# A change to a kernel

A Trainium2 kernel in raw Bass. Each change is traced through the code before it is run; then its result is given, and at the end why.

## The inputs

From the reference program:

~~~python
D_MODEL = 1024
BATCH = 1
SEQ = 512
DEPTH = 1
CHUNK = 64
Q_BLOCK = 128
ROPE_THETA = 500000.0
EPS = 1e-6
NEG = -1e30
MLA_HEADS = 8
MLA_Q_LORA = 384
MLA_KV_LORA = 256
MLA_NOPE = 64
MLA_ROPE = 32
MLA_V = 64
DSA_HEADS = 8
DSA_HEAD_DIM = 64
DSA_ROT = DSA_HEAD_DIM // 4
IDX_HEADS = 8
IDX_DIM = 64
IDX_ROT = IDX_DIM // 4
DSA_TOPK_MAX = 256
N_GROUPS = 8
EXPERTS_PER_GROUP = 4
N_EXPERTS = N_GROUPS * EXPERTS_PER_GROUP
EXPERT_FF = 256
TOPK_IN_GROUP = 2
IN_SIZES = (
    MLA_Q_LORA,
    MLA_KV_LORA,
    MLA_ROPE,
    DSA_HEADS * DSA_HEAD_DIM,
    DSA_HEADS * DSA_HEAD_DIM,
    DSA_HEADS * DSA_HEAD_DIM,
    IDX_HEADS * IDX_DIM,
    IDX_DIM,
    IDX_HEADS,
    D_MODEL,
    D_MODEL,
)
IN_WIDTH = sum(IN_SIZES)
MEM_LEN = 256
HEAD_DIM = 64
SB_HEADS = 8
SB_WIDTH = SB_HEADS * HEAD_DIM
DIL_CONFIG = ((128, 1), (512, 4), (2048, 16))
N_DIL_GROUPS = 3
DIL_HEADS_PER_GROUP = 4
DIL_HEADS = N_DIL_GROUPS * DIL_HEADS_PER_GROUP
DIL_WIDTH = DIL_HEADS * HEAD_DIM
def setup_inputs(seed=0):
    out = dict(first_inputs(seed))
    for name, value in second_inputs(seed + 1).items():
        if name != "x":
            out[name + "_2"] = value
    return out
def setup_inputs(seed=0):
    import zlib
    import numpy as np
    out = dict(_drawn_inputs(seed))
    spreads = {}
    factors = {'mla_q_norm_g': 4.127,
     'mla_kv_norm_g': 3.608,
     'b_router_group': 4.617,
     'b_router_expert': 5.729,
     'g_mix_2': 5.387,
     'g_mem_2': 8.0,
     'g_q_dil_2': 8.0,
     'g_k_dil_2': 8.0,
     'g_q_mem_2': 8.0,
     'g_k_mem_2': 8.0,
     'b_gate_2': 8.0,
     'g_ffn_2': 41.086}
    for name, (base, spread) in spreads.items():
        noise = np.random.default_rng([zlib.crc32(name.encode()), seed]).standard_normal(out[name].shape)
        drawn = base * np.exp(spread * noise) if base else spread * noise
        out[name] = __import__('jax').numpy.asarray(drawn.astype(out[name].dtype))
    for name, factor in factors.items():
        out[name] = (out[name] * factor).astype(out[name].dtype)
    return out
~~~

## The kernel

This version passes the check below. Parts that the changes do not touch are left out, as marked.

~~~python
from contextlib import ExitStack
import numpy as np
import concourse.bass as bass
from concourse import mybir
F32 = mybir.dt.float32
F32R = mybir.dt.float32r
U32 = mybir.dt.uint32
I32 = mybir.dt.int32
ALU = mybir.AluOpType
ACT = mybir.ActivationFunctionType
AX = mybir.AxisListType
EPS = 1e-6
NEG = -1e30
CONST = {}
# ... lines 15 to 71 left out
def lay(i):
# ... lines 73 to 75 left out
    def flat(*parts):
        return [np.ascontiguousarray(p).reshape(-1) for p in parts]
# ... lines 78 to 133 left out
        self.sem, self.value, self.base = sem, base, base
    def __call__(self, count):
        return self.sem, self.base + count
    def up(self, by):
        self.value += by
        return self.sem, by
class Own:
    def __init__(self, sem):
        self.sem, self.n = sem, 0
# ... lines 143 to 148 left out
def span(k, w=128):
    return slice(w * k, w * k + w)
def program(nc, d, out, sizes):
    ctx = ExitStack()
    with ctx:
# ... lines 154 to 163 left out
        def sem(name, new=False):
# ... lines 165 to 174 left out
        def sems(names, new=False):
            return [sem(n, new) for n in names.split()]
        bank = [ctx.enter_context(nc.psum_tensor(f"bank{k}", [128, 512], F32))[:, :] for k in range(8)]
        C = sb("C", [128, NCONST], ctx)
# ... lines 179 to 181 left out
        cc = lambda n: C[:, CONST[n][0]:CONST[n][0] + CONST[n][1]]
        gg = lambda n: G[:, GAIN[n][0]:GAIN[n][0] + GAIN[n][1]]
        ident = cc("ident")
        vs, as_ = Own(sem("dve_step").sem), Own(sem("act_step").sem)
        in_x, in_c, in_g = sems("in_x in_c in_g")
        n_sq, n_var, n_root, n_rows, n_turn, n_keptA, n_keptV = sems("n_sq n_var n_root n_rows n_turn n_keptA n_keptV")
# ... lines 188 to 231 left out
        def warm(e, times, bk, w=512):
            for _ in range(times):
                e.matmul(bank[bk][:, 0:w], ident, C[:, 0:w], start=True, stop=True)
        class Norm:
# ... lines 236 to 259 left out
            def act_keep(self, e):
                for k in range(0, 8, 2):
                    e.wait_ge(*n_turn(8 * self.turn + k + 1))
                    e.activation(self.dst[:, k, :], bank[k], ACT.Copy, scale=self.gain[:, k:k + 1]).then_inc(*n_keptA.up(1))
            def dve_keep(self, e):
                for k in range(1, 8, 2):
                    e.wait_ge(*n_turn(8 * self.turn + k + 1))
                    e.tensor_scalar(self.dst[:, k, :], bank[k], self.gain[:, k:k + 1], None, ALU.mult).then_inc(*n_keptV.up(1))
# ... lines 268 to 288 left out
        class Attention:
            def __init__(self, c, tag, banks, blocks, heads, q, k, v, keys, bias, scale, width, P, PT, ON, oT):
# ... lines 291 to 293 left out
                self.NM, self.RS, self.RI = (sb(n + tag, [128, self.n], c) for n in ("NM", "RS", "RI"))
                self.MX = None if bias else sb("MX" + tag, [128, self.n], c)
                (self.scored, self.reduced, self.powered, self.turned, self.keptA, self.keptV, self.valued,
                 self.normed, self.flipped, self.stored) = sems(" ".join(
# ... lines 298 to 304 left out
            def pe(self, e, step):
# ... lines 306 to 314 left out
                if 0 <= n < self.n:
# ... lines 316 to 318 left out
                    if h == 0 and i >= 2:
                        e.wait_ge(*self.stored(i - 1))
# ... lines 321 to 325 left out
                if 0 <= n < self.n:
                    i, h = self.unit(n)
                    e.wait_ge(*self.powered(n + 1))
# ... lines 329 to 334 left out
                if n < self.n:
                    i, h = self.unit(n)
                    if n:
                        e.wait_ge(*(self.reduced if self.bias else self.powered)(n))
                    e.matmul(self.banks[0][:, 0:self.keys(i)], self.q(i, h), self.k(i, h), start=True, stop=True).then_inc(*self.scored.up(1))
            def dve(self, e, step):
                n = step - 6
                if 0 <= n < self.n:
                    i, h = self.unit(n)
                    if h == self.heads - 1:
# ... lines 345 to 351 left out
                        e.tensor_tensor(v3(self.ON[i % len(self.ON)]), v3(self.banks[2 + i % 2]),
                                        self.RI[:, s].unsqueeze(2).to_broadcast([128, self.heads, self.width]), ALU.mult).then_inc(*self.normed.up(1))
# ... lines 354 to 362 left out
                if 0 <= n < self.n:
# ... lines 364 to 366 left out
                    if self.bias:
                        if n >= len(self.P):
                            e.wait_ge(*self.turned(n - len(self.P) + 1))
                        e.tensor_tensor_reduce(self.P[n % len(self.P)][:, 0:kn], self.banks[0][:, 0:kn], self.bias(i, h), -self.scale, 3e38,
                                               ALU.add, ALU.min, self.NM[:, n:n + 1]).then_inc(*self.reduced.up(1))
                    else:
                        k = vs(e.tensor_reduce(self.MX[:, n:n + 1], self.banks[0][:, 0:kn], AX.X, ALU.max))
                        e.wait_ge(vs.sem, k)
                        e.tensor_scalar(self.NM[:, n:n + 1], self.MX[:, n:n + 1], -self.scale, None, ALU.mult).then_inc(*self.reduced.up(1))
            def act(self, e, step):
# ... lines 377 to 391 left out
                if 0 <= n < self.n:
# ... lines 393 to 398 left out
                    e.activation(p, p if self.bias else self.banks[0][:, 0:kn], ACT.Exp, bias=self.NM[:, n:n + 1],
                                 scale=-1.0 if self.bias else self.scale, accum_out=self.RS[:, n:n + 1]).then_inc(*self.powered.up(1))
            def store(self, e, i, bk):
                kk = self.heads * self.width // 128
                e.activation(self.oT[:, :, span(self.rows(i))], bk[:, 0:128 * kk].rearrange("p (k t) -> p k t", k=kk), ACT.Copy).then_inc(*self.stored.up(1))
            def steps(self):
                return self.n + 7
        with ExitStack() as c0:
# ... lines 407 to 410 left out
            with ExitStack() as c1:
                norm = Norm(c1, "mix", 0, 0, None, "mix")
                t_hi, t_lo = sems("t_hi t_lo")
                with nc.Block() as block:
# ... lines 415 to 431 left out
                    def _(e):
# ... lines 433 to 435 left out
                        for k in range(8):
                            e.wait_ge(*t_hi(k + 1))
                            e.scalar_tensor_tensor(r(HTl[:, k, :]), bank[k], norm.gain[:, k:k + 1], HTh[:, k, :], ALU.mult, ALU.subtract).then_inc(*t_lo.up(1))
# ... lines 439 to 442 left out
            with ExitStack() as c1:
# ... lines 444 to 463 left out
                r_prod, r_out, r_sq, r_var, r_root, r_work, r_turn, r_keep = sems("r_prod r_out r_sq r_var r_root r_work r_turn r_keep")
                i_logit, i_relu, i_sum = sems("i_logit i_relu i_sum")
                q_hi, q_lo, b_odd = sems("q_hi q_lo b_odd")
# ... lines 467 to 486 left out
                def dve_quarter(e, t, j):
                    raw, hi, lo = quarter(t, j)
                    e.wait_ge(*q_hi(4 * t + j + 1))
                    e.tensor_tensor(r(lo), raw, hi, ALU.subtract).then_inc(*q_lo.up(1))
# ... lines 491 to 713 left out
                att_a = Attention(c1, "a", bank[4:8], 4, 8, lambda i, h: qaT[:, h, span(last(i))], lambda i, h: kaT[:, h, 0:seen(i)],
                                  lambda i, h, j: va[:, j, span(h, 64)], seen,
                                  lambda i, h: cc("ba")[:, 512 - seen(i):512], float(96 ** -0.5), 64, Pa, PTa, [ckvT[:, 1, :]], oTa)
                att_a.rows = att_b.rows = last
                with nc.Block() as block:
# ... lines 719 to 723 left out
                    def _(e):
                        for step in range(att_b.steps()):
                            att_b.pe(e, step)
                            if step < 5:
                                warm(e, 1, 3)
# ... lines 729 to 741 left out
            class Gates:
                def __init__(self, c, tag, tiles, out_tiles, branches, width, bias, x_in):
# ... lines 744 to 753 left out
                    (self.w_hi, self.w_lo, self.gated, self.sig, self.projected, self.mul, self.y_sum, self.y_hi, self.y_lo,
                     self.x_mm, self.x_add, self.p_hi, self.p_lo, self.o_hi, self.o_lo) = sems(" ".join(n + tag for n in (
# ... lines 756 to 783 left out
                def dve_split(self, e, n):
                    t, w, hi, lo = self.parts(n)
                    e.wait_ge(*self.w_hi(n + 1))
                    e.tensor_tensor(r(lo), weight(t)[:, 0:w], hi, ALU.subtract).then_inc(*self.w_lo.up(1))
                    if n < 8:
                        tb, raw, hi, lo = self.branch_part(n)
                        e.wait_ge(*self.p_hi(n + 1))
                        e.tensor_tensor(r(lo), raw, hi, ALU.subtract).then_inc(*self.p_lo.up(1))
# ... lines 792 to 804 left out
                def pe(self, e):
                    warm(e, 5, 7)
# ... lines 807 to 873 left out
                def dve(self, e):
                    self.dve_split(e, 0)
                    for b, (oT, kk, where) in enumerate(self.branches):
                        e.wait_ge(*self.o_hi(b + 1))
                        e.tensor_tensor(r(oT[1]), oT[0], self.OH[b], ALU.subtract).then_inc(*self.o_lo.up(1))
                    self.dve_split(e, 1)
                    for m in range(8):
# ... lines 881 to 896 left out
                        e.tensor_tensor(r(self.YL[:, m, :]), g[0], self.YH[:, m, :], ALU.subtract).then_inc(*self.y_lo.up(1))
# ... lines 898 to 902 left out
            with ExitStack() as c1:
                ZR = sb("ZR", [128, 257], c1)
                zeros, hs_zero = sems("zeros hs_zero")
                g1 = Gates(c1, "1", lambda m: 10 + m, (18, 19), [((oTa, oTal), 4, lambda m: (10 + m, 2048)), ((oTb, oTbl), 4, lambda m: (10 + m, 2560))], 256, None,
                           x_in=32)
                with nc.Block() as block:
# ... lines 909 to 912 left out
                    def _(e):
# ... lines 914 to 919 left out
                        e.wait_ge(*g1.gated(16))
# ... lines 921 to 923 left out
                    block.tensor(g1.pe)
                    block.scalar(g1.act)
                    block.vector(g1.dve)
# ... lines 927 to 942 left out
        with ExitStack() as c0:
# ... lines 944 to 961 left out
            (m_hturn, m_hxh, m_hxl, m_uph, m_upl, m_dnh, m_dnl, m_up, m_silu, m_hn, m_turn, m_hhh, m_hhl, m_down, m_out, m_add) = sems(
# ... lines 963 to 972 left out
            def dve_up(e, n):
                for half_ in range(2):
                    c = span(half_, 2048)
                    e.wait_ge(*m_uph(2 * n + half_ + 1))
                    e.tensor_tensor(r(UP[n % 3][1][:, c]), UP[n % 3][0][:, c], UH[n % 2][:, c], ALU.subtract).then_inc(*m_upl.up(1))
# ... lines 978 to 1007 left out
            me_in, k_sq, k_var, k_root, k_rows, k_turn, k_kept, kv_mm, kv_out, kv_done = sems(
                "me_in k_sq k_var k_root k_rows k_turn k_kept kv_mm kv_out kv_done")
            with ExitStack() as c1:
# ... lines 1011 to 1026 left out
                e_logit, e_off, e_exp, e_off2, e_exp2, e_count, e_group, e_slot = sems("e_logit e_off e_exp e_off2 e_exp2 e_count e_group e_slot")
# ... lines 1028 to 1030 left out
                with nc.Block() as block:
# ... lines 1032 to 1048 left out
                    def _(e):
                        warm(e, 8, 7)
# ... lines 1051 to 1057 left out
                        for k in range(8):
                            for b in range(2):
                                if k == 0:
                                    e.wait_ge(*k_rows(b + 1))
                                i = e.transpose(bank[2 + k // 2][:, 256 * (k % 2) + 128 * b:256 * (k % 2) + 128 * b + 128], ME[:, b, span(k)], ident)
                            if k % 2:
                                i.then_inc(*k_turn.up(1))
                            if k == 3:
                                e.wait_ge(*e_group(1))
                                e.matmul(bank[1][:, 0:32], cc("before"), GO.rearrange("p b g -> p (b g)"), start=True, stop=True)
                                i = e.matmul(bank[1][:, 32:64], cc("ones"), GO.rearrange("p b g -> p (b g)"), start=True, stop=True)
# ... lines 1069 to 1098 left out
                    def _(e):
# ... lines 1100 to 1107 left out
                        vs(e.tensor_scalar(G8, cc("iota")[:, 0:8], 128.0, None, ALU.mult))
                        vs(e.tensor_scalar(GX, cc("iota")[:, 0:8], 128.0, -128.0 * (NT - 1), ALU.mult, ALU.add))
                        vs(e.tensor_scalar(T3, cc("iota")[:, 0:3], 128.0, 128.0, ALU.mult, ALU.add))
# ... lines 1111 to 1124 left out
                        e.tensor_tensor(EX, LG[:, :, 0:8], g8[:, :, 0:1].to_broadcast([128, 4, 8]), ALU.subtract).then_inc(*e_off.up(1))
# ... lines 1126 to 1129 left out
                        e.tensor_tensor(GO, cc("iota")[:, 0:8].unsqueeze(1).to_broadcast([128, 4, 8]), f8[:, :, 0:1].to_broadcast([128, 4, 8]),
# ... lines 1131 to 1135 left out
                        vs(e.reciprocal(s1[:, 1, :], s1[:, 0, :]))
# ... lines 1137 to 1141 left out
                        e.tensor_tensor(s1[:, 2, :], g2[:, :, 1], g2[:, :, 0], ALU.subtract).then_inc(*e_off2.up(1))
# ... lines 1143 to 1146 left out
                        io = cc("iota")[:, 0:32].unsqueeze(1).to_broadcast([128, 4, 32])
# ... lines 1148 to 1159 left out
                        f = vs(e.reciprocal(s1[:, 4, :], s1[:, 4, :]))
# ... lines 1161 to 1176 left out
                        k = vs(e.tensor_tensor(T8, EN, TL, ALU.subtract))
                        vs(e.tensor_tensor(RG, RK[:, 0:4, :], G8.unsqueeze(1).to_broadcast([128, 4, 8]), ALU.add))
                        e.wait_ge(vs.sem, k)
                        k = vs(e.scalar_tensor_tensor(T8, T8, 128.0, GX, ALU.mult, ALU.subtract))
# ... lines 1181 to 1190 left out
                        then(e.tensor_tensor(GT, EN.unsqueeze(1).to_broadcast([128, NO, 8]),
                                             col(cc("iota")[:, 0:NO]).to_broadcast([128, NO, 8]), ALU.is_le))
                        then(e.tensor_reduce(GI, GT, AX.X, ALU.add))
                        then(e.tensor_scalar(GI, GI, 512.0, None, ALU.mult))
                        then(e.tensor_tensor(IF, cc("rows").unsqueeze(1).to_broadcast([128, NO, 4]), col(GI).to_broadcast([128, NO, 4]), ALU.add))
# ... lines 1196 to 1207 left out
            yg_in = sems("yg_in0 yg_in1 yg_in2 yg_in3", True)
            FREE[18], FREE[19], FREE[20] = m_up(NU - 1), m_up(NU), m_down(NU)
            def pe_build(e, t, part):
# ... lines 1211 to 1215 left out
                for q in range(4):
                    i = e.transpose(bank[3][:, span(q)], HR(t)[:, span(4 * part + q)], ident)
# ... lines 1218 to 1224 left out
            def dve_build(e, t, part):
# ... lines 1226 to 1228 left out
                e.tensor_tensor(r(HXl[place(t) - 1][:, s, :]), bank[3].rearrange("p (a b) -> p a b", a=4), HXh[place(t) - 1][:, s, :], ALU.subtract).then_inc(*m_hxl.up(1))
# ... lines 1230 to 1234 left out
            f_gain, f_sq, f_var, f_root, f_fin, q_mm, q_keptA, q_keptV = sems("f_gain f_sq f_var f_root f_fin q_mm q_keptA q_keptV")
            h2_hi, h2_lo, qw_hi, qw_lo = sems("h2_hi h2_lo qw_hi qw_lo")
# ... lines 1237 to 1255 left out
            def dve_job(e, t, part):
                c = span(part, sizes[t] // 2)
                e.wait_ge(*jw_hi(2 * (t - 24) + part + 1))
                e.tensor_tensor(r(JW[t % 2][2][:, c]), JW[t % 2][0][:, c], JW[t % 2][1][:, c], ALU.subtract).then_inc(*jw_lo.up(1))
# ... lines 1260 to 1268 left out
            def dve_second(e, g):
                raw, hi, lo = SECOND[g]
                for n in range(2):
                    e.wait_ge(*qw_hi(2 * g + n + 1))
                    e.tensor_tensor(r(lo[:, span(n, 2048)]), raw[:, span(n, 2048)], hi[:, span(n, 2048)], ALU.subtract).then_inc(*qw_lo.up(1))
            def act_two_norms(e):
                e.activation(SLU[1][:, 0:1], cc("ones")[:, 0:1], ACT.Sqrt)
# ... lines 1276 to 1293 left out
            def dve_two_norms(e):
# ... lines 1295 to 1304 left out
                for k in range(8):
                    e.wait_ge(*h2_hi(k + 1))
                    e.scalar_tensor_tensor(r(HTl[:, k, :]), bank[k], norm2.gain[:, k:k + 1], HTh[:, k, :], ALU.mult, ALU.subtract).then_inc(*h2_lo.up(1))
                dve_second(e, 1)
                dve_second(e, 2)
            def pe_first_products(e):
                norm2.pe_turn(e)
                for u in range(8):
                    g, j = divmod(u, 4)
# ... lines 1314 to 1322 left out
                for u in range(8, 16):
                    g, tb = divmod(u, 4)
# ... lines 1325 to 1346 left out
            def dve_down(e, n):
                e.wait_ge(*m_dnh(n + 1))
                e.tensor_tensor(r(DN[n % 3][1]), DN[n % 3][0], DH[n % 2], ALU.subtract).then_inc(*m_dnl.up(1))
            with nc.Block() as block:
# ... lines 1351 to 1418 left out
                def _(e):
# ... lines 1420 to 1422 left out
                    for step in range(NU + 2):
# ... lines 1424 to 1439 left out
                        if 0 <= n < NU:
# ... lines 1441 to 1443 left out
                            for q in range(2):
                                i = e.transpose(bank[2][:, span(q)], HN[n % 2][:, span(q)], ident)
# ... lines 1446 to 1468 left out
                    warm(e, 6, 7)
# ... lines 1470 to 1472 left out
                def _(e):
# ... lines 1474 to 1505 left out
                    for u in range(0, 16, 2):
# ... lines 1507 to 1512 left out
                        dst, scale = second_out(u)
                        e.activation(dst, bank[u % 8], ACT.Copy, scale=scale).then_inc(*q_keptA.up(1))
                @block.vector
                def _(e):
# ... lines 1517 to 1519 left out
                    for step in range(NU + 2):
# ... lines 1521 to 1529 left out
                        if 0 <= n < NU:
                            e.wait_ge(*m_hhh(n + 1))
                            e.tensor_tensor(r(HHl[n % 3]), bank[2][:, 0:256], HHh[n % 3], ALU.subtract).then_inc(*m_hhl.up(1))
# ... lines 1533 to 1545 left out
                    for u in range(1, 16, 2):
# ... lines 1547 to 1552 left out
                        dst, scale = second_out(u)
                        e.tensor_scalar(dst, bank[u % 8], scale, None, ALU.mult).then_inc(*q_keptV.up(1))
        release()
        with ExitStack() as c0:
            oTs, oTsl = sb2("oTs", [128, 4, 512], c0)
            oTd_at = nc.sbuf_base
            oTd, oTdl = sb2("oTd", [128, 2, 512], c0)
# ... lines 1560 to 1566 left out
            def cols(a, g, b):
                if g == 0:
                    return a[:, span(b)]
                if g == 1:
                    return a.rearrange("p (t b) -> p b t", b=4)[:, b, :]
                return a.rearrange("p (l b r) -> p b r l", b=4, r=4)[:, b, :, :]
            def dve_squares(e, sq, ss, var, src, width, used, inc):
                if used[1]:
                    e.wait_ge(*used)
                k = vs(e.tensor_tensor(sq, src, src, ALU.mult))
# ... lines 1577 to 1580 left out
            def dve_headnorm(e, src, heads, width, o, var, t):
                dve_newton(e, o, var, t, True)
                return e.tensor_tensor(src, src, o.unsqueeze(2).to_broadcast([128, heads, width]), ALU.mult)
            with ExitStack() as c1:
# ... lines 1585 to 1594 left out
                SV = [sb(f"SV{n}", [128, 384], c1) for n in range(5)]
# ... lines 1596 to 1603 left out
                (s_score, s_mask, s_abs, s_keep, s_sum, s_power, s_turn, s_ptA, s_ptV, s_value, s_rows, s_flip, s_out) = sems(
                    "s_score s_mask s_abs s_keep s_sum s_power s_turn s_ptA s_ptV s_value s_rows s_flip s_out")
                j_sq, j_out, j_var, j_root, j_norm, j_turn, j_keep, j_cols, j_odd = sems("j_sq j_out j_var j_root j_norm j_turn j_keep j_cols j_odd")
# ... lines 1607 to 1610 left out
                s_odd, s_pad = sems("s_odd s_pad")
                def act_pad(e, i):
                    zero = cc("ba")[:, 0:1].unsqueeze(2).to_broadcast([128, 4, 128])
# ... lines 1614 to 1619 left out
                def pe_stick(e, step):
                    n = step - 8
                    if 0 <= n < 32 and n % 8 == 7:
                        i = n // 8
                        e.wait_ge(*s_rows(i + 1))
                        for j in range(4):
                            f = e.transpose(bank[2 + i % 2][:, span(j)], ON[:, span(j)], ident)
                        f.then_inc(*s_flip.up(1))
                    n = step - 7
                    if 0 <= n < 32:
                        i, h = divmod(n, 8)
# ... lines 1631 to 1637 left out
                    if 0 <= n < 32:
                        i, h = divmod(n, 8)
# ... lines 1640 to 1642 left out
                        for j in range(i + 1):
                            f = e.transpose(TB[n % 2][:, span(j)], Z[n % 6][:, span(j)], ident)
                        f.then_inc(*s_turn.up(1))
                    n = step
                    if n < 32:
                        i, h = divmod(n, 8)
# ... lines 1649 to 1656 left out
                def act_stick(e, step):
# ... lines 1658 to 1683 left out
                    if 0 <= n < 32:
# ... lines 1685 to 1693 left out
                        e.activation(a, a, ACT.Ln, bias=1.0).then_inc(*s_keep.up(1))
                def dve_stick(e, step):
                    n = step - 1
                    if 0 <= n < 32:
# ... lines 1698 to 1701 left out
                        e.tensor_tensor(Z[n % 6][:, 0:kn], bank[0][:, 0:kn], cc("bs")[:, 512 - kn:512], ALU.add).then_inc(*s_mask.up(1))
# ... lines 1703 to 1710 left out
                    if 0 <= n < 32:
# ... lines 1712 to 1720 left out
                        e.tensor_tensor(z, z, p, ALU.subtract).then_inc(*s_sum.up(1))
                def job(u):
                    if u < 16:
                        return 24 + u // 4, 384, lambda x, k: x[:, k, span(u % 4)]
                    g, b = divmod(u - 16, 4)
                    return 28 + g, 256, lambda x, k: x[:, k, :] if g == 2 else cols(x[:, k, :], g, b)
                FREE[28] = FREE[29] = FREE[30] = j_mm(28)
                def pe_jobs(e, step):
# ... lines 1729 to 1747 left out
                    if 0 <= n < 16:
# ... lines 1749 to 1751 left out
                        for j in range(3):
                            i = e.transpose(bank[6][:, span(j)], SV[n % 5][:, span(j)], ident)
                        i.then_inc(*j_turn.up(1))
                def act_jobs(e, step):
# ... lines 1756 to 1764 left out
                    if 0 <= n < 16:
                        g, tb = divmod(n, 4)
                        dst, gain, j0 = (dqT, dkT)[g // 2], gg(("qd", "kd")[g // 2]), 3 * (g % 2)
                        e.wait_ge(*j_turn(n + 1))
                        if j0 == 0:
                            e.activation(dst[:, 0:3, span(tb)], bank[6][:, 0:384].rearrange("p (k t) -> p k t", k=3), ACT.Copy, scale=gain).then_inc(*j_keep.up(1))
                        else:
                            e.activation(dst[:, 3, span(tb)], bank[6][:, 0:128], ACT.Copy, scale=gain)
                            for j in (1, 2):
                                src = bank[6][:, span(j)].rearrange("p (l b r) -> p b r l", b=4, r=4)
                                o = dst[:, 3 + j, :].rearrange("p (b r l) -> p b r l", b=4, r=4)[:, :, :, 8 * tb:8 * tb + 8]
                                i = e.activation(o, src, ACT.Copy, scale=gain)
                            i.then_inc(*j_keep.up(1))
                    u = step - 1
                    if 0 <= u < 28:
                        t, w, _ = job(u)
                        e.wait_ge(*j_mm(u + 1))
                        if u < 16:
# ... lines 1783 to 1785 left out
                            dst = SV[u % 5]
                            if u >= 5:
                                e.wait_ge(*j_turn(u - 4))
                        else:
                            dst = dvN[:, (u - 16) // 4, u % 4, :]
                        e.activation(dst, bank[4 + u % 2][:, 0:w], ACT.Copy).then_inc(*j_out.up(1))
                    p, zero = slice(3 * (step % 2), 3 * (step % 2) + 3), cc("ba")[:, 0:1].unsqueeze(2).to_broadcast([128, 3, 512])
# ... lines 1793 to 1803 left out
                def dve_jobs(e, step):
# ... lines 1805 to 1807 left out
                    if 24 <= u < 28:
# ... lines 1809 to 1813 left out
                        for x, o in ((HTh, HPh), (HTl, HPl)):
                            src = x.rearrange("p k (l b r) -> p b k r l", b=4, r=4)[:, b]
                            i = e.tensor_copy(r(o.rearrange("p k (r l) -> p k r l", r=4)), src)
# ... lines 1817 to 1854 left out
            with ExitStack() as c1:
                oTg = sb("oTg", [128, 3, 2, 512], c1)
                ME = sb("KV", [128, 2, 1024], c1)
                mqT = sb("mqT", [128, 4, 512], c1)
                MT = sb("PM", [128, 8, 256], c1)
                LS = sb("LS", [128, 12, 4], c1)
                Pd = [sb(f"Pd{n}", [128, 256], c1) for n in range(3)]
                PTd = [sb(f"PTd{n}", [128, 256], c1) for n in range(2)]
                OG = [sb(f"OG{n}", [128, 256], c1) for n in range(2)]
                assert nc.sbuf_base <= bd_at
                sb("biases", [128, (bd_at - nc.sbuf_base) // 4 + 2048], c1)
                mv = ME[:, 0, :].rearrange("p (b n) -> p b n", b=2)
                mkT = ME[:, 1, :].rearrange("p (h t) -> p h t", h=4)
                LT, MM = dqT[0:4, 0:3, :], dqT[0:4, 3, :]
                MS = [oTm[:, 2, :], oTm[:, 3, :], oTd[:, 0, :], oTd[:, 1, :]]
                sq = oTm[:, 0, :].rearrange("p (h f) -> p h f", h=4)
                ss, va_, rt, th = (sb(n, [128, 4], c1) for n in ("ssm", "vam", "rtm", "thm"))
                k_hvar, k_hroot, k_norm, k_flip, k_store, mv_in = sems("k_hvar k_hroot k_norm k_flip k_store mv_in")
                mq_in = [sem(f"mq_in{n}") for n in range(6)]
                x_ln, x_ls, x_flip, x_lt, x_off, x_exp, x_w, x_sel, x_mix = sems("x_ln x_ls x_flip x_lt x_off x_exp x_w x_sel x_mix")
                class Dilated(Attention):
                    def store(self, e, i, bk):
                        g, b = divmod(i, 4)
                        for j in range(2):
                            src = bk[:, span(j)]
                            f = e.activation(cols(oTg[:, g, j, :], g, b), src.rearrange("p (r l) -> p r l", r=4) if g == 2 else src, ACT.Copy)
                        f.then_inc(*self.stored.up(1))
                def d_q(i, h):
                    g, b = divmod(i, 4)
                    return cols((dqT, dqO)[h % 2][:, 2 * g + h // 2, :], g % 2, b)
                def d_k(i, h):
                    g, b = divmod(i, 4)
                    a = dkT[:, 2 * g + h // 2, :]
                    return a[:, 128 * max(b - 1, 0):128 * b + 128] if g == 0 else cols(a, g % 2, b)
                def d_bias(i, h):
                    g, b = divmod(i, 4)
                    if g == 0:
                        return BD[:, 256 * h + (0 if b else 128):256 * h + 256]
                    return BD[:, 512 + 512 * g + 128 * h:640 + 512 * g + 128 * h]
                att_d = Dilated(c1, "d", bank[0:4], 12, 4, d_q, d_k, lambda i, h, j: dvN[:, i // 4, (max(i - 1, 0) + j) if i < 4 else i % 4, span(h, 64)],
                                lambda i: 256 if 0 < i < 4 else 128, d_bias, 0.125, 64, Pd, PTd, OG, None)
                mt2 = MT.rearrange("p k n -> p (k n)")
                att_m = Attention(c1, "m", bank[4:8], 4, 4, lambda i, h: mqT[:, h, span(i)], lambda i, h: mkT[:, h, :],
# ... lines 1898 to 1900 left out
                def pe_memory(e, step):
                    u = step - NORM0 - 2
                    if 0 <= u < 6:
# ... lines 1904 to 1906 left out
                        for j in range(4):
                            i = e.transpose(bank[6 + u % 2][:, span(j)], MS[u % 4][:, span(j)], ident)
# ... lines 1909 to 1912 left out
                    if step >= ATT0:
                        att_m.pe(e, step - ATT0)
                def act_memory(e, step):
                    u = step - NORM0 - 2
                    if 0 <= u < 6:
                        e.wait_ge(*k_flip(u + 1))
                        dst = mqT[:, :, span(u)] if u < 4 else mkT[:, :, span(u % 2)]
                        e.activation(dst, bank[6 + u % 2].rearrange("p (k t) -> p k t", k=4), ACT.Copy, scale=gg("qm" if u < 4 else "km")).then_inc(*k_store.up(1))
                    u = step - NORM0
                    if 0 <= u < 6:
                        e.wait_ge(*k_hvar(u + 1))
                        if u:
                            e.wait_ge(*k_norm(u))
                        act_inverse_root(e, rt, va_).then_inc(*k_hroot.up(1))
                    if step >= ATT0:
                        att_m.act(e, step - ATT0)
                def dve_memory(e, step):
                    u = step - NORM0 - 1
                    if 0 <= u < 6:
                        e.wait_ge(*k_hroot(u + 1))
                        dve_headnorm(e, MS[u % 4].rearrange("p (h f) -> p h f", h=4), 4, 128, rt, va_, th).then_inc(*k_norm.up(1))
                    u = step - NORM0
                    if 0 <= u < 6:
                        e.wait_ge(*mq_in[u](16))
# ... lines 1937 to 1990 stand in the diff
                        for tb in range(4):
                            e.dma_start(MS[tb], d["mqs"][span(tb), :]).then_inc(*mq_in[tb].up(16))
                        e.dma_start(mv, d["mkv"][:, 2:4, :]).then_inc(*mv_in.up(16))
                        for b in range(2):
                            e.wait_ge(*k_flip(b + 1))
                            e.dma_start(MS[b], d["mkv"][:, b, :]).then_inc(*mq_in[4 + b].up(16))
                        e.wait_ge(*att_d.scored(48))
                        load_weights(e, 34)
                    @block.tensor
                    def _(e):
# ... lines 2001 to 2006 stand in the diff
                        exp_and_ln(e)
# ... lines 2008 to 2013 stand in the diff
                        e.wait_ge(*bd_in(16))
# ... lines 2015 to 2020 stand in the diff
            with ExitStack() as c1:
                g2 = Gates(c1, "2", lambda m: 31 + 2 * m, (47, 48), [((oTs, oTsl), 4, lambda m: (32 + 2 * m, 0)), ((oTd, oTdl), 2, lambda m: (32 + 2 * m, 512)),
                                                                     ((oTm, oTml), 4, lambda m: (32 + 2 * m, 768))], 384, gg("bg2"), x_in=48)
                with nc.Block() as block:
                    @block.sync
                    def _(e):
                        load_weights(e, 49)
                        e.wait_ge(*g2.gated(24))
                        e.dma_start(X, d["xs"].rearrange("(b p) n -> p b n", p=128)).then_inc(*in_x.up(16))
                    block.tensor(g2.pe)
                    block.scalar(g2.act)
                    block.vector(g2.dve)
        release()
        cw.close()
        WD, AD = d["wspill"], d["aspill"]
        TW, NT3, NC = 32, 384, 12
        with ExitStack() as c0:
# ... lines 2038 to 2050 left out
            r_used, r_gelu, r_gate, r_ids, g_in, g_mul = sems("r_used r_gelu r_gate r_ids g_in g_mul")
            u_in, v_in = [sem(f"u_in{n}") for n in range(3)], [sem(f"v_in{n}") for n in range(2)]
            ld, ws_done, ga_done = sem("ld"), [sem(f"ws_done{n}") for n in range(2)], [sem(f"ga_done{n}") for n in range(4)]
            f_hi, f_lo, f_mm, f_gelu = sems("f_hi f_lo f_mm f_gelu")
# ... lines 2055 to 2065 left out
            def dve_u(e, n):
                e.wait_ge(*f_hi(n + 1))
                e.tensor_tensor(r(UR[n % 3][1]), UR[n % 3][0], UH[n % 2][1], ALU.subtract).then_inc(*f_lo.up(1))
            def pe_first(e, q, bk, prior):
                n, j = divmod(q, 2)
# ... lines 2071 to 2111 left out
            ORDER = [30, 31] + list(range(30))
# ... lines 2113 to 2115 left out
            g_prod, g_hi, g_lo, v_hi, v_lo, y_mm, y_add = sems("g_prod g_hi g_lo v_hi v_lo y_mm y_add")
            ww_in, a_in = [sem(f"ww_in{n}") for n in range(2)], [sem(f"a_in{n}") for n in range(2)]
            def load_w(e, k):
                if k >= 2:
                    e.wait_ge(*g_prod(k - 1))
                src = WD[:, :, span(ORDER[k], 4 * TW)].rearrange("c p f -> p c f")
                e.dma_start(WW[k % 2].rearrange("p a n -> p (a n)").rearrange("p (c f) -> p c f", c=NC), src).then_inc(*ww_in[k % 2].up(16))
# ... lines 2123 to 2145 left out
            def dve_gate(e, g):
                e.wait_ge(*g_hi(g + 1))
                e.tensor_tensor(r(GL[g % 2]), AV[g % 2], GH[g % 2], ALU.subtract).then_inc(*g_lo.up(1))
# ... lines 2149 to 2154 left out
            def dve_v(e, n):
                c = span(n % 2, 512)
                e.wait_ge(*v_hi(n + 1))
                e.tensor_tensor(r(VR[n // 2 % 2][1][:, :, c]), VR[n // 2 % 2][0][:, :, c], VH[n % 3], ALU.subtract).then_inc(*v_lo.up(1))
            with ExitStack() as cx:
# ... lines 2160 to 2171 left out
                p_wh, p_wl, p_q, p_qt, p_sc, p_sk, p_top = sems("p_wh p_wl p_q p_qt p_sc p_sk p_top")
# ... lines 2173 to 2186 left out
                def dve_q(e, h):
                    e.wait_ge(*p_wh(h + 1))
                    e.tensor_tensor(r(QW[h % 2][1]), QW[h % 2][0], QH[h % 2], ALU.subtract).then_inc(*p_wl.up(1))
# ... lines 2190 to 2267 left out
                c_off, c_exp, c_sel, c_flip, c_ia, h_one, h_hot, o_mm, o_copy = sems("c_off c_exp c_sel c_flip c_ia h_one h_hot o_mm o_copy")
                iota16 = cc("iota")[:, 0:16].unsqueeze(1).to_broadcast([128, 128, 16])
# ... lines 2270 to 2272 left out
                def dve_chosen(e, tb, part):
# ... lines 2274 to 2300 left out
                    elif part in (9, 12):
# ... lines 2302 to 2305 left out
                        if part == 12:
                            e.tensor_tensor(PF[:, 0], S16, S16[:, :, 0:1].to_broadcast([128, 8, 16]), ALU.subtract).then_inc(*c_off.up(1))
                        return
                    else:
                        e.wait_ge(*c_exp(CHOSEN.index(tb) + 1))
                        then(e.tensor_reduce(SM, PF[:, 1], AX.X, ALU.add))
                        then(e.reciprocal(SM, SM))
# ... lines 2313 to 2329 left out
                def pe_chosen(e, tb, part):
                    if part == 13 and tb < 3:
# ... lines 2332 to 2334 left out
                        for a in range(3):
                            i = e.transpose(bank[5][:, span(a)], SEL[:, a].rearrange("p h s -> p (h s)"), ident)
                        i.then_inc(*c_flip.up(1))
                def dve_hot(e, n):
# ... lines 2339 to 2342 left out
                    for a, dst in enumerate((OA[n % 3], OB[n % 3])):
                        i = e.tensor_tensor(dst, cc("iota").unsqueeze(1).to_broadcast([128, 4, 128]), IA[:, a, span(n, 4)].unsqueeze(2).to_broadcast([128, 4, 128]), ALU.is_equal)
# ... lines 2345 to 2365 left out
                LAST = 8
                NQ, NM = 9, 28 + 98 + LAST
                MATCH = [[] for _ in range(NM)]
# ... lines 2369 to 2430 left out
                with nc.Block() as block:
                    @block.sync
                    def _(e):
# ... lines 2434 to 2441 left out
                        for step in range(NQ + NM):
# ... lines 2443 to 2485 left out
                    def _(e):
                        warm(e, 6, 7)
                        norm.pe_turn(e)
                        e.wait_ge(*n_keptV(4 + 4))
                        warm(e, 5, 0)
                        e.wait_ge(*n_keptV(4 + 8))
                        for step in range(NQ + NM):
# ... lines 2493 to 2507 left out
                    def _(e):
# ... lines 2509 to 2515 left out
                        for step in range(NQ + NM):
# ... lines 2517 to 2534 left out
                            if step == NQ + NM - 3:
                                act_v(e, 0)
                            if step == NQ + NM - 2:
                                act_gate(e, 0)
                        for step in (NQ + NM - 2, NQ + NM - 1):
# ... lines 2540 to 2549 left out
                    def _(e):
                        norm.dve_rows(e)
                        dve_q(e, 0)
                        for k in range(8):
                            e.wait_ge(*n_keptA(4 + k + 1))
                            e.scalar_tensor_tensor(r(HL_[:, k, :]), bank[k], norm.gain[:, k:k + 1], HH_[:, k, :], ALU.mult, ALU.subtract).then_inc(*n_keptV.up(1))
# ... lines 2556 to 2558 left out
                        for step in range(NQ + NM):
# ... lines 2560 to 2579 left out
                            if step == NQ + NM - 3:
                                dve_v(e, 0)
                                dve_prod(e, 0)
                            if step == NQ + NM - 2:
# ... lines 2584 to 2616 left out
~~~

## The check

Each version is built for the chip and then run in the instruction-level simulator with its race detector on. The run must end, and the outputs must be finite and agree with the reference within bounds. A version can fail by a data race, a semaphore race, a deadlock, NaN or inf, wrong values, a read of memory that it has not written, or a refusal by the build. The simulator fills memory that was never written with NaN and refuses most reads of bytes that still belong to an earlier tile.

## Change 1, to the kernel above

~~~diff
--- before.py
+++ after.py
@@ -1937,54 +1937,81 @@
                         dve_squares(e, sq, ss, va_, MS[u % 4].rearrange("p (h f) -> p h f", h=4), 128, k_norm(u), k_hvar)
                     if step >= ATT0:
                         att_m.dve(e, step - ATT0)
+                LNS, FLIP = 34, 36
+                RAW, DIV = [bank[n] for n in (0, 1, 2, 3, 7, 4)], [bank[5], bank[6]]
+                flat = lambda g0, g1: LS[:, 4 * g0:4 * g1, :].rearrange("p i h -> p (i h)")
+                def pe_flip(e, n):
+                    if n % 4 == 0 and n != 4:
+                        e.wait_ge(*x_ls(n // 8 + 1))
+                    e.transpose(bank[4 + n // 4][0:4, span(n % 4)], LS[:, n, :], ident).then_inc(*x_flip.up(1))
+                def dve_place(e, n):
+                    g, b = divmod(n, 4)
+                    e.wait_ge(*x_flip(n + 1))
+                    src = bank[4 + g][0:4, span(b)]
+                    return vs(e.tensor_copy(cols(LT[:, g, :], g, b), src.rearrange("p (r l) -> p r l", r=4) if g == 2 else src))
+                def act_logs(e, g0, g1):
+                    e.wait_ge(*att_d.powered(16 * g1))
+                    e.activation(flat(g0, g1), att_d.RS[:, 16 * g0:16 * g1], ACT.Ln).then_inc(*x_ln.up(1))
+                def dve_logs(e, g0, g1):
+                    e.wait_ge(*x_ln(g0 // 2 + 1))
+                    e.tensor_tensor(flat(g0, g1), flat(g0, g1), att_d.NM[:, 16 * g0:16 * g1], ALU.subtract).then_inc(*x_ls.up(1))
+                def pe_early(e, step):
+                    n = step - FLIP
+                    if n == 0:
+                        e.wait_ge(*att_m.stored(4))
+                    if 0 <= n < 8:
+                        pe_flip(e, n)
+                def dve_early(e, step):
+                    if step == LNS + 1:
+                        dve_logs(e, 0, 2)
+                    n = step - FLIP - 2
+                    if 0 <= n < 8:
+                        placed[0] = dve_place(e, n)
+                    if n == 8:
+                        e.wait_ge(vs.sem, placed[0])
+                        placed[0] = vs(e.tensor_tensor(MM, LT[:, 0, :], LT[:, 1, :], ALU.max))
+                placed = [0]
                 def pe_mix(e):
-                    e.wait_ge(*x_ls(1))
-                    for g in range(3):
-                        for b in range(4):
-                            i = e.transpose(bank[g][0:4, span(b)], LS[:, 4 * g + b, :], ident)
-                        i.then_inc(*x_flip.up(1))
+                    for n in range(8, 12):
+                        pe_flip(e, n)
                     warm(e, 8, 7)
-                    e.wait_ge(*x_w(1))
+                    e.wait_ge(*x_exp(1))
                     for u in range(6):
                         j, g = divmod(u, 3)
-                        if u >= 4:
-                            e.wait_ge(*x_mix(u - 3))
-                        e.matmul(bank[u % 4], cc("sel")[0:4, span(j)], LT[:, g, :], start=True, stop=True).then_inc(*x_sel.up(1))
+                        e.matmul(RAW[u], cc("sel")[0:4, span(j)], LT[:, g, :], start=True, stop=True).then_inc(*x_sel.up(1))
+                    e.wait_ge(*x_w(1))
+                    for j in range(2):
+                        e.matmul(DIV[j], cc("sel")[0:4, span(j)], MM, start=True, stop=True).then_inc(*x_sel.up(1))
                 def act_mix(e):
-                    e.wait_ge(*att_d.powered(48))
-                    e.activation(att_d.RI, att_d.RS, ACT.Ln).then_inc(*x_ln.up(1))
+                    act_logs(e, 2, 3)
                     e.wait_ge(*x_off(1))
                     e.activation(LT, LT, ACT.Exp).then_inc(*x_exp.up(1))
                 def dve_mix(e):
-                    e.wait_ge(*x_ln(1))
-                    e.tensor_tensor(LS.rearrange("p i h -> p (i h)"), att_d.RI, att_d.NM, ALU.subtract).then_inc(*x_ls.up(1))
-                    for g in range(3):
-                        e.wait_ge(*x_flip(g + 1))
-                        for b in range(4):
-                            src = bank[g][0:4, span(b)]
-                            k = vs(e.tensor_copy(cols(LT[:, g, :], g, b), src.rearrange("p (r l) -> p r l", r=4) if g == 2 else src))
+                    dve_logs(e, 2, 3)
+                    for n in range(8, 12):
+                        k = dve_place(e, n)
                     e.wait_ge(vs.sem, k)
-                    for a, b in ((LT[:, 0, :], LT[:, 1, :]), (MM, LT[:, 2, :])):
-                        k = vs(e.tensor_tensor(MM, a, b, ALU.max))
-                        e.wait_ge(vs.sem, k)
+                    k = vs(e.tensor_tensor(MM, MM, LT[:, 2, :], ALU.max))
+                    e.wait_ge(vs.sem, k)
                     m3 = MM.unsqueeze(1).to_broadcast([4, 3, 512])
                     e.tensor_tensor(LT, LT, m3, ALU.subtract).then_inc(*x_off.up(1))
                     e.wait_ge(*x_exp(1))
                     for a, b in ((LT[:, 0, :], LT[:, 1, :]), (MM, LT[:, 2, :])):
                         k = vs(e.tensor_tensor(MM, a, b, ALU.add))
                         e.wait_ge(vs.sem, k)
-                    k = vs(e.reciprocal(MM, MM))
-                    e.wait_ge(vs.sem, k)
-                    e.tensor_tensor(LT, LT, m3, ALU.mult).then_inc(*x_w.up(1))
+                    e.reciprocal(MM, MM).then_inc(*x_w.up(1))
                     for u in range(6):
                         j, g = divmod(u, 3)
                         e.wait_ge(*x_sel(u + 1))
                         dst = oTd[:, j, :] if g == 0 else oTg[:, g, j, :]
-                        e.tensor_tensor(dst, oTg[:, g, j, :], bank[u % 4], ALU.mult).then_inc(*x_mix.up(1))
+                        e.tensor_tensor(dst, oTg[:, g, j, :], RAW[u], ALU.mult).then_inc(*x_mix.up(1))
                         if g:
                             e.wait_ge(*x_mix(u + 1))
                             k = vs(e.tensor_tensor(oTd[:, j, :], oTd[:, j, :], oTg[:, g, j, :], ALU.add))
                             e.wait_ge(vs.sem, k)
+                    for j in range(2):
+                        e.wait_ge(*x_sel(7 + j))
+                        vs(e.tensor_tensor(oTd[:, j, :], oTd[:, j, :], DIV[j], ALU.mult))
                 with nc.Block() as block:
                     @block.sync
                     def _(e):
@@ -2001,6 +2028,7 @@
                         for step in range(att_d.steps()):
                             pe_memory(e, step)
                             att_d.pe(e, step)
+                            pe_early(e, step)
                         pe_mix(e)
                     @block.scalar
                     def _(e):
@@ -2008,6 +2036,8 @@
                         for step in range(att_d.steps() + 1):
                             act_memory(e, step)
                             att_d.act(e, step)
+                            if step == LNS:
+                                act_logs(e, 0, 2)
                         act_mix(e)
                     @block.vector
                     def _(e):
@@ -2015,6 +2045,7 @@
                         for step in range(att_d.steps()):
                             dve_memory(e, step)
                             att_d.dve(e, step)
+                            dve_early(e, step)
                         dve_mix(e)
             ca.close()
             release()
~~~

### Trace

1. Hunks in diff order.
   - Constants `LNS, FLIP = 34, 36`, `RAW` = banks 0, 1, 2, 3, 7, 4, `DIV` = banks 5, 6, and `flat` over `LS`.
   - `pe_flip(n)` transposes `LS[:, n, :]` into `bank[4 + n // 4][0:4, span(n % 4)]` and raises `x_flip` once per transpose, where the old code raised it once per four.
   - `dve_place(n)` copies that strip into `LT` after `x_flip(n + 1)`.
   - `act_logs` and `dve_logs` are split into groups 0–1 and group 2 (`x_ln`, `x_ls`).
   - `pe_early` and `dve_early` run flips and places 0–7 inside the step loop, and a first maximum goes into `MM`.
   - `pe_mix`, `act_mix` and `dve_mix` use unnormalised weights, six raw products and two reciprocal products.
   - The three loops gain their calls.

2. Counts of the log semaphores. `act_logs(0,2)` and `act_logs(2,3)` raise `x_ln` to 1 and 2, and `dve_logs` waits for `x_ln(g0 // 2 + 1)`, which is 1 and then 2. `x_ls` goes 1, 2. `pe_flip` waits at n = 0 for `x_ls(1)` and at n = 8 for `x_ls(2)`; n = 4 follows n = 0 on the same queue. `x_flip` ends at 12 and the last place waits for 12. `x_sel` ends at 8 and the last waits are 7 and 8. All close.

3. Are the logs taken from finished statistics? `act_logs(0,2)` waits for `att_d.powered(32)`, so `RS[:, 0:32]` is complete. `flat(0, 2)` is `LS[:, 0:8, :]`, 32 columns, equal to `16 * g0:16 * g1`. Group 2 gives `LS[:, 8:12, :]` and 32:48, after `powered(48)`. `NM` columns were written before the exponentials that read them, so `x_ln` covers them. No fault.

4. Does the early write of `LT` destroy queries? `LT` is `dqT[0:4, 0:3, :]` and `MM` is `dqT[0:4, 3, :]`, while `d_q` reads slot `2 * g + h // 2`. Groups 0 and 1 use slots 0–3 for units 0–31; units 32–47 use slots 4 and 5. The first place is at DVE step 38 and waits for `x_flip(1)`, raised by a PE instruction issued after score 36. Slots 0, 1 and 3 are dead by then; slot 2 is written only in `dve_mix` and `act_mix`. TensorE completes matmuls in program order, so the earlier reads are finished. Closed.

5. Can `pe_early` hang on `att_m.stored(4)` at step 36? `att_m` has 16 units and 23 PE steps from `ATT0`. `ATT0` is on a line left out, so whether all of them precede step 36 is not shown. The same wait releases banks 4–7 from `att_m` before the flips write banks 4 and 5.

6. Banks of flips against places. The first four flips write `bank[4][0:4, span(0..3)]` at PE steps 36, 37, 38, 39. `dve_place(0)` runs at DVE step 38 after `e.wait_ge(*x_flip(n + 1))`, that is `x_flip(1)`. It reads `bank[4][0:4, span(0)]`, the same bank and the same quadrant (partitions 0–3) that flips 2 and 3 write. Is anything ordering them? `x_flip(1)` orders only flip 0 before it. PE score 39 waits for `reduced(39)`, raised by the reduction of unit 38. If that reduction is in DVE step 38 it precedes `dve_early`, so place 0 comes after it on the queue and flip 3 can run beside place 0. The unit offset of that reduction is left out, so this early pair rests partly on an unseen line.

7. The late flips need no unseen line. `pe_mix` begins with `for n in range(8, 12): pe_flip(e, n)`. All four write `bank[6][0:4, ...]` back to back; n = 8 waits for `x_ls(2)`, and n = 9, 10, 11 wait for nothing. In `dve_mix`, after `dve_logs(e, 2, 3)`, `dve_place(e, 8)` waits for `x_flip(9)` only. As soon as flip 8 completes, DVE may read bank 6 while PE writes columns 128–511 of bank 6. Place 9 waits for `x_flip(10)` and meets flips 10 and 11 the same way. Place 11 alone follows all writes.

8. Does disjointness of columns save it? The Trainium skill's PSUM page says that a TensorE write and a VectorE read on one bank and quadrant at once raise `PSUM_COLLISION` even at disjoint columns, and that the guard must be by bank and quadrant, not by address. The partitions are 0–3 on both sides, so both are in quadrant 0. The removed code kept the rule: it raised `x_flip` after the four transposes of a bank, and DVE touched bank g only after `x_flip(g + 1)`. The new count gives that protection away. The fault stands.

9. Timing of the pair in step 7. Flips 9–11 follow flip 8 on the PE queue with no wait between, and the DVE queue is already stopped at `x_flip(9)`. Nothing holds the read back until flip 11 ends, so the overlap is not a rare interleaving. Even if a schedule missed it, no semaphore orders the two.

10. Remaining banks. RAW products use banks 0–3, 7 and 4 after `x_exp(1)`. `x_exp` comes after `x_off`, which DVE raises after all places, so bank 4 is free. Banks 0–3 were last used by `att_d`; ACT's stores precede its `x_exp` in its strict queue. `DIV` writes banks 5 and 6 after `x_w(1)`, also after the places, while DVE reads only RAW banks. Six distinct RAW banks mean no reuse, so the dropped `x_mix` wait on PE loses nothing.

11. Values. `reciprocal(MM, MM)` is the sum's inverse, spread by `cc("sel")` and multiplied once per `j` after the three terms are added. This equals the old normalised sum. `LT` is not rewritten after `x_exp`, so the raw products read stable bytes. In `dve_early`, n = 8 is step 46, within the 55 steps, and it waits for `placed[0]` before the maximum. `dve_mix` waits for a later `vs` count, which covers that `MM` write. The final multiply follows the wait on the last addition. No wrong value here.

12. Weighing. The arithmetic, the aliasing and the semaphore counts close. The finding is the shared bank: flips 9–11 write bank 6 while places 8–10 read it, with the same shape in banks 4 and 5. The hidden `ATT0` leaves a smaller doubt about a hang. The forecast is a race by PSUM bank conflict between PE and DVE; a pass is possible only if the detector judges PSUM by address.

Verdict before the run: it fails with a data race (chance of passing: 30 in 100).

### Result

The version failed with a data race.

~~~text
PsumBankConflict: PSUM bank conflict (core 0): DVE READ(bank4) and the earlier PE WRITE(bank4) both use PSUM bank 4, partitions 0-31, and nothing orders them: the earlier instruction is PE instruction #5513 and engine DVE is only synchronized with PE instructions through #5512.
Prior Instruction I-12439 :  PE Matmult out=[dt.float32@bank4_set+128:[[512, 4], [1, 128]]] in=[dt.float32@C_set:[[2184, 128], [1, 128]], dt.float32@LS_set+4:[[48, 128], [1, 4]]] start_tensor_calc=True stop_tensor_calc=True is_transpose=True tile_size=(128, 32) tile_position=(0, 0)  update:S[e_group]++1
Current Instruction I-13343 : DVE TensorCopy wait:S[e_group]>=2 out=[dt.float32@dqT_set:[[3072, 4], [1, 128]]] in=[dt.float32@bank4_set:[[512, 4], [1, 128]]]  update:S[dve_step]++1
~~~

## Trying a fix

Step 6 found it, and step 7 its late form. The DVE TensorCopy is `dve_place(e, 0)` on bank4; PE #5513, `bank4_set+128` from `LS_set+4`, is flip 1. Each place has to wait for all four flips of its bank, with early places late enough for that.

~~~diff
--- before.py
+++ after.py
@@ -1947,5 +1947,5 @@
                 def dve_place(e, n):
                     g, b = divmod(n, 4)
-                    e.wait_ge(*x_flip(n + 1))
+                    e.wait_ge(*x_flip(4 * g + 4))
                     src = bank[4 + g][0:4, span(b)]
                     return vs(e.tensor_copy(cols(LT[:, g, :], g, b), src.rearrange("p (r l) -> p r l", r=4) if g == 2 else src))
@@ -1965,5 +1965,5 @@
                     if step == LNS + 1:
                         dve_logs(e, 0, 2)
-                    n = step - FLIP - 2
+                    n = step - FLIP - 4
                     if 0 <= n < 8:
                         placed[0] = dve_place(e, n)
~~~

Waits become 4, 8 and 12, so no flip writes a bank being read. Synchronization only through #5512 suggests DVE step 38 reduces unit 37; waiting there for flip 3 could deadlock behind score 39. Place 0 moves to step 40, likely after unit 39's reduction, and flip 3 directly follows score 39. The first maximum lands at step 48 of 55, and counts stay unchanged. The remaining risk is a hidden second fault. Chance of passing: 86 in 100.

The patched version passed the check.

The pass confirms that whole-bank waits of 4, 8 and 12 remove the conflict and that the loop still ends; the patched version was not run on a chip. It cures the fault, giving up the copy of a strip beside later flips of its bank. The move from 2 to 4 steps was not tested alone. Its need, and the reduction of unit 37 at step 38, are inferred from the message, because the line that sets the unit offset is left out.

## Why change 1 failed

The deciding rule, in the message and in the Trainium skill's PSUM page, is bank and quadrant, not address. Before the change, `x_flip` rose only after all four transposes of a bank, so no copy could read a bank that was still being written. That page reports collisions at disjoint columns with wrong data, so a chip could raise `PSUM_COLLISION` and copy wrong data if the two overlap in time (not run).

The trace in hindsight. The forecast was right. Steps 7 and 8 decided it, by rule and mechanism, but on flips 9–11 in bank 6; the message names the earlier flip 1 and place 0 in bank 4. Step 6 came near, yet its "that flips 2 and 3 write" leaves out flip 1, which also writes bank 4 and is the one reported. It rested on an unseen line: its "If that reduction is in DVE step 38" concerned unit 38, while the message points likely to unit 37. In that case the reduction of unit 38 comes after place 0 on the DVE queue, so score 39 and flip 3 come after place 0 too, and only flips 1 and 2 can run beside it. The late race of step 7 is absent from the patched version, where places 8–11 wait for all twelve flips. Step 5's doubt about a hang is settled for the simulator: the patched version has the same wait for `att_m.stored(4)` and ended.

To carry over. When a semaphore increment moves from once per PSUM bank to once per strip, check whether the producer still writes other columns of that bank and quadrant while the consumer reads the released strip.
